# A change to a kernel

A Trainium2 kernel in Tile. Each change is traced through the code before it is run; then its result is given, and at the end why.

## The inputs

From the reference program:

~~~python
D_MODEL = 2048
BATCH = 1
SEQ = 256
DEPTH = 1
RET_HEADS = 4
RET_HEAD_DIM = 256
RET_WIDTH = RET_HEADS * RET_HEAD_DIM
RET_CHUNK = 128
RET_ROPE_THETA = 10000.0
MOBA_HEADS = 8
MOBA_HEAD_DIM = 128
MOBA_WIDTH = MOBA_HEADS * MOBA_HEAD_DIM
MOBA_BLOCK = 256
MOBA_TOPK = 3
MOBA_Q_CHUNK = 64
ROPE_THETA = 500000.0
ROT_DIM = MOBA_HEAD_DIM // 4
D_FF = 5632
CONV_WIDTH = 3
EPS = 1e-6
IN_SIZES = (RET_WIDTH, RET_WIDTH, RET_WIDTH, RET_WIDTH,
            MOBA_WIDTH, MOBA_WIDTH, MOBA_WIDTH,
            D_MODEL, D_MODEL)
IN_TOTAL = sum(IN_SIZES)
kernel_name = "hybrid_retention_moba_convffn"
_drawn_inputs = setup_inputs
def setup_inputs(seed: int = 0) -> dict:
    key = jax.random.key(seed)
    ks = jax.random.split(key, 14)
    f32 = jnp.float32
    def normal(k, shape, scale):
        return jax.random.normal(k, shape, f32) * scale
    def gain(k, shape):
        return 1.0 + 0.05 * jax.random.normal(k, shape, f32)
    return {
        "x": jax.random.normal(ks[0], (BATCH, SEQ, D_MODEL), f32),
        "attn_norm_w": gain(ks[1], (DEPTH, D_MODEL)),
        "w_in": normal(ks[2], (DEPTH, D_MODEL, IN_TOTAL), D_MODEL ** -0.5),
        "ret_norm_w": gain(ks[3], (DEPTH, RET_WIDTH)),
        "w_ret_up": normal(ks[4], (DEPTH, RET_WIDTH, D_MODEL), RET_WIDTH ** -0.5),
        "w_moba_up": normal(ks[5], (DEPTH, MOBA_WIDTH, D_MODEL), MOBA_WIDTH ** -0.5),
        "w_out": normal(ks[6], (DEPTH, D_MODEL, D_MODEL), D_MODEL ** -0.5),
        "ffn_norm_w": gain(ks[7], (DEPTH, D_MODEL)),
        "w_ffn_up": normal(ks[8], (DEPTH, D_MODEL, 2 * D_FF), D_MODEL ** -0.5),
        "conv_w": normal(ks[9], (DEPTH, CONV_WIDTH, 2 * D_FF), CONV_WIDTH ** -0.5),
        "conv_b": normal(ks[10], (DEPTH, 2 * D_FF), 0.01),
        "w_ffn_down": normal(ks[11], (DEPTH, D_FF, D_MODEL), D_FF ** -0.5),
        "final_norm_w": gain(ks[12], (D_MODEL,)),
    }
def setup_inputs(seed=0):
    import zlib
    import numpy as np
    out = dict(_drawn_inputs(seed))
    spreads = {}
    factors = {'ret_norm_w': 3.491, 'conv_b': 8.0}
    for name, (base, spread) in spreads.items():
        noise = np.random.default_rng([zlib.crc32(name.encode()), seed]).standard_normal(out[name].shape)
        drawn = base * np.exp(spread * noise) if base else spread * noise
        out[name] = __import__('jax').numpy.asarray(drawn.astype(out[name].dtype))
    for name, factor in factors.items():
        out[name] = (out[name] * factor).astype(out[name].dtype)
    return out
~~~

## The kernel

This version passes the check below. Parts that the changes do not touch are left out, as marked.

~~~python
import functools
from contextlib import ExitStack
import numpy as np
import concourse.bass as bass
import concourse.tile as tile
from concourse import mybir
from concourse._compat import with_exitstack
F32 = mybir.dt.float32
F32R = mybir.dt.float32r
AF = mybir.ActivationFunctionType
OP = mybir.AluOpType
AX = mybir.AxisListType
PSUM = bass.MemoryType.PSUM
P = 128
S = 256
NT = S // P
D = 2048
KD = D // P
RH, RD = 4, 256
MH, MD = 8, 128
DFF = 5632
NFB = DFF // P
CW = 512
# ... lines 24 to 26 left out
NVEC = V_CONV + 4 * 2 * NFB
RAW_BUFS, PART_BUFS = 4, 4
def pieces_in():
    rw, mw = RH * RD, MH * MD
    rq, rk, rv, rg = 0, rw, 2 * rw, 3 * rw
    mq = 4 * rw
    mk, mv = mq + mw, mq + 2 * mw
    gr = mq + 3 * mw
    gm = gr + D
    out = []
    for hg in range(2):
        for hp in range(2):
            h = 4 * hg + 2 * hp
            out.append(("mqk", h, [(b + MD * x, MD) for x in (h, h + 1) for b in (mk, mq)]))
            if hp == 0:
                out.append(("mv", hg, [(mv + CW * hg, CW)]))
    for hg in range(2):
        vg = [("rv", hg, [(rv + CW * hg, CW)]), ("rg", hg, [(rg + CW * hg, CW)])]
        qk = [("rqk", h, [(rk + RD * h, RD), (rq + RD * h, RD)]) for h in (2 * hg, 2 * hg + 1)]
        out += qk + vg if hg else vg + qk
    gates = [(("gr", c, [(gr + CW * c, CW)]), ("gm", c, [(gm + CW * c, CW)])) for c in range(D // CW)]
    return out, gates
def plan():
    first, gates = pieces_in()
    groups = [(k, n, "w_in", cols, D) for k, n, cols in first]
    for c in range(D // CW):
        for k, n, cols in gates[c]:
            groups.append((k, n, "w_in", cols, D))
        groups.append(("um", c, "w_moba_up", [(CW * c, CW)], MH * MD))
        groups.append(("ur", c, "w_ret_up", [(CW * c, CW)], RH * RD))
    for c in range(D // CW):
        groups.append(("wo", c, "w_out", [(CW * c, CW)], D))
    for f in range(0, NFB, 2):
        cols = [(b + P * x, P) for x in (f, f + 1) for b in (0, DFF)]
        groups.append(("up", f, "w_ffn_up", cols, D))
    for c in range(D // CW):
        groups.append(("dn", c, "w_ffn_down", [(CW * c, CW)], DFF))
    return groups
SEVEN = ((4, 5, 7, 8, 10, 11, 13, 14, 16, 17), (2, 3, 5, 6, 8, 9, 11, 12, 14, 15))
SEVEN_K = ((0, 1, 2, 3, 4, 5, 6, 7, 8, 9), (4, 5, 6, 7, 2, 3, 8, 9, 0, 1))
IN_PLACE = (4, 7, 10, 13, 16)
SUMS_IN_UP = (6, 10, 12, 16, 20, 24, 28, 32, 36, 38)
SUMS_FROM = {1: (2, "xb2"), 4: (4, "xb1"), 5: (3, "ua"), 6: (5, "xb1"), 7: (6, "q1"), 8: (7, "q1"), 10: (8, "wb"),
# ... lines 70 to 76 stand in the diff
    for i in range(n):
        k = where.index(i) if i in where else rest.pop(0)
        out.append((i in where, [(g, k) for g in first]))
    return out
def middle():
    out = []
    for c in range(D // CW):
        out += paired([("gr", c), ("gm", c)], SEVEN_GATES[c], KD // 2)
        for g in (("um", c), ("ur", c)):
            out += [(False, [(g, k), (g, k + 1)]) for k in (0, 2)]
    for p in range(2):
        out += paired([("wo", 2 * p), ("wo", 2 * p + 1)], SEVEN_OUT[p], KD // 2)
    return out
def down():
    out = []
    for p, where in enumerate(SEVEN):
        c = 2 * p
        rest = list(range(len(where), NFB // 4 * 2))
        for i in range(NFB // 2):
            if p == 1 and i == NFB // 2 - 4:
                for d in (c, c + 1):
                    out += [(False, [(rest[j], d), (rest[j + 1], d)]) for j in (0, 2)]
                break
            k = SEVEN_K[p][where.index(i)] if i in where else rest.pop(0)
            out.append((i in where, [(k, c), (k, c + 1)]))
    return out
@with_exitstack
def block(ctx: ExitStack, tc: tile.TileContext, a):
# ... lines 105 to 107 left out
    rp = ctx.enter_context(tc.tile_pool(name="rp", bufs=1, side="right"))
    wp = ctx.enter_context(tc.tile_pool(name="wp", bufs=1))
    wq = ctx.enter_context(tc.tile_pool(name="wq", bufs=1))
    ps = ctx.enter_context(tc.tile_pool(name="ps", bufs=1, space=PSUM))
    banks = ExitStack()
    spare = {"att": banks.enter_context(tc.tile_pool(name="psa", bufs=1, space=PSUM))}
# ... lines 114 to 122 stand in the diff
    wts = a["wts"]
    n_halves = wts.shape[0]
    at_half, order = {}, []
    for kind, n, _, _, rows in groups:
        at_half[kind, n] = sum(r for *_, r in groups[:len(at_half)]) // 256
    for kind, n, _, _, rows in groups:
        if kind == "gr" and n == 0:
            order += [at_half[g] + k for _, two in middle() for g, k in two]
        if kind == "up" or len(order) < at_half["gr", 0]:
# ... lines 132 to 158 stand in the diff
    def load(n, *some):
        if n < n_halves:
            if n not in raws:
                raws[n] = rp.tile([P, 2 * CW], F32, name="raw", bufs=RAW_BUFS)
            if n - 1 in ready:
                nc.sync.dma_start(raws[n][:, :CW], wts[order[n], :, :CW])
                nc.sync.dma_start(raws[n][:, CW:], differences[ready[n - 1], :, 3 * CW:])
# ... lines 166 to 171 stand in the diff
                parts[n] = [wp.tile([P, 2 * CW], F32R, name=x, bufs=PART_BUFS) for x in ("whi", "wlo")]
            for w in some or spans(n):
                split2(parts[n][0][:, w], parts[n][1][:, w], raws[n][:, w])
            if not some or some[0] == spans(n)[-1]:
                raws.pop(n)
                load(n + RAW_BUFS)
    def split2(hi, lo, full, scale=None):
        if scale is None:
            nc.scalar.activation(hi, full, AF.Copy)
            nc.vector.tensor_sub(lo, full, f32(hi))
        else:
            nc.scalar.activation(hi, full, AF.Copy, scale=scale)
            nc.vector.scalar_tensor_tensor(lo, full, scale, f32(hi), op0=OP.mult, op1=OP.subtract)
    stream, between = [], []
    def mm(out, a, b, to=between, **kw):
        to.append(lambda: nc.tensor.matmul(out, a, b, **kw))
# ... lines 188 to 199 left out
    def flip(out, full):
        between.append(lambda: nc.tensor.transpose(out, full, ident))
    def issue():
        middle = len(stream) // 2
        for one_mm in stream[:middle] + between + stream[middle:]:
# ... lines 205 to 211 left out
    def second_pair():
        if "up" not in spare:
            banks.close()
            spare.pop("att")
            spare["up"] = banks.enter_context(tc.tile_pool(name="psu", bufs=1, space=PSUM))
        return spare["up"].tile([P, 2, 512], F32, name="acc2", bufs=2)
    def pair(ap):
        return ap.rearrange("p (a t) -> p a t", a=2)
    def twice(ap):
        return ap[:, None, :].to_broadcast([ap.shape[0], 2, ap.shape[1]])
# ... lines 222 to 228 left out
    def across(r):
        t = att("across")
        for j in range(NT):
# ... lines 232 to 234 left out
    def spawn(task, *args, after=0):
        def stages():
            for _ in range(after):
                yield
            rest = task(*args)
            if rest is not None:
                yield from rest
        tasks.append(stages())
    def run_tasks():
        for g in list(tasks):
            try:
                next(g)
            except StopIteration:
                tasks.remove(g)
# ... lines 249 to 253 left out
    mhalf = sb.tile([P, NT], F32, name="mhalf")
    nc.gpsimd.memset(mhalf, -0.5)
    xtiles = []
    for i, n in enumerate((4, 4, 2, 6)):
        x = px.tile([P, n, 2, S], F32R, name=f"xb{i}", bufs=1)
        xtiles += [x[:, j:j + 2] for j in range(0, n, 2)]
    xb = [xtiles[k // 2][:, k % 2] for k in range(KD)]
    xh, xl = [[x[:, i, :] for x in xb] for i in range(2)]
    ot = {k: px.tile([P, 8, S], F32R, name="ot" + k) for k in ("rh", "rl", "mh", "ml")}
    orows = a["out"].rearrange("(t p) d -> p t d", p=P)
    xrows = a["x"].rearrange("(t p) d -> p t d", p=P)
    p0 = pool(right, "p0", "right")
    p1 = pool(left, "p1")
    k1 = {}
    big = {}
    xts, big["xt"] = {}, {}
    def load_x(k, n=4):
        if k % 8 == 0:
            x = big["xt"][k // 8] = wq.tile([P, 2, D // 2], F32, name="xt", tag=f"q{k // 8}", bufs=1)
# ... lines 273 to 275 left out
    def part_x(k):
        for j in range(k, min(k + 2, KD)):
            split2(xh[j], xl[j], xts[j // 4][:, j % 4, :], vec[:, V_ATTN + j:V_ATTN + j + 1])
            if k == 0:
                part(0, spans(0)[j])
    def setup():
        cst = {}
        def fetch(*names):
            for name in names:
                p = a[name].shape[0]
                cst[name] = p0.tile([p, a[name].shape[1]], F32, name=name)
                nc.sync.dma_start(cst[name], a[name])
        for _ in range(3):
            yield
        sums = p0.tile([P, NT, 2], F32, name="sums")
# ... lines 291 to 315 left out
        nc.vector.reduce_sum(ss, sums, axis=AX.X)
# ... lines 317 to 330 left out
    def keep_v(fulls, vh, vl):
        for t, full in enumerate(fulls):
            split2(vh[:, t], vl[:, t], full.rearrange("p (h d) -> p h d", h=vh.shape[2]), k1["r1"][:, t:t + 1])
    swap16 = [(i + 16) % 32 for i in range(32)]
    def summed(acc, name):
        full = p1.tile([P, 2, S], F32, name=name, tag="full", bufs=2)
# ... lines 337 to 339 left out
    def moba(full, h):
        sw = p1.tile([32, 2, S], F32, name="sw", tag="tmp", bufs=2)
        nc.vector.stream_shuffle(sw, full[:32], swap16)
        nc.vector.tensor_mul(full, full, twice(k1["mcos"]))
        nc.vector.tensor_mul(sw, sw, twice(k1["msin"]))
        nc.vector.tensor_add(full[:32], full[:32], sw)
        yield
        both = p1.tile([P, 2, 2, S], F32R, name="mkq", tag="kq", bufs=4)
        kh, kl = both[:, 0], both[:, 1]
        split2(kh, kl, full)
        yield
# ... lines 351 to 353 left out
        yield
        st = p1.tile([P, 3, 2], F32, name="st", bufs=2)
        pe = p1.tile([P, 384], F32, name="pe", bufs=2)
        rows = (slice(0, P), slice(P, 384))
        own = s[:, :512].rearrange("p (t k) -> p t k", k=S)[:, :, :P]
        nc.vector.tensor_add(own, own, twice(k1["mask"]))
        for t, w in enumerate(rows):
            nc.vector.tensor_reduce(st[:, 0, t:t + 1], s[:, w], axis=AX.X, op=OP.max, negate=True)
        nc.vector.tensor_scalar_mul(st[:, 1, :], st[:, 0, :], MD ** -0.5)
        yield
        for t, w in enumerate(rows):
            nc.scalar.activation(pe[:, w], s[:, w], AF.Exp, scale=MD ** -0.5, bias=st[:, 1, t:t + 1],
                                 accum_out=st[:, 2, t:t + 1])
        ri = p1.tile([P, 2], F32, name="ri", bufs=2)
        nc.vector.reciprocal(ri, st[:, 2, :])
        for t, w in enumerate(rows):
            nc.vector.tensor_scalar_mul(pe[:, w], pe[:, w], ri[:, t:t + 1])
        yield
# ... lines 372 to 375 left out
        yield
        th = p1.tile([P, 384], F32R, name="th", bufs=2)
        tl = p1.tile([P, 384], F32R, name="tl", bufs=2)
        split2(th, tl, pt[:, :384])
        yield
        o = att("o")
        vh, vl = now["mv", h // 4]
        v = [[x[:, t, h % 4, :] for x in (vh, vl)] for t in range(NT)]
        mm3(o[:, :S], *v[0], th[:, :S], tl[:, :S], True, False)
        mm3(o[:, P:S], *v[1], th[:, S:], tl[:, S:], False, True)
        yield
        split2(ot["mh"][:, h, :], ot["ml"][:, h, :], o[:, :S])
    def retention(fulls, h):
        hv = slice((h % 2) * RD, (h % 2 + 1) * RD)
        hs, ls = [], []
        for full in fulls:
            b = p1.tile([P, 2, S], F32, name="rb", tag="tmp", bufs=2)
            for i in range(2):
                nc.vector.tensor_mul(b[:, i, :], full[:, 1 - i, :], k1["rsin"][:, i, :])
            nc.vector.tensor_mul(full, full, twice(k1["rcos"]))
            nc.vector.tensor_add(full, full, b)
        yield
        for full in fulls:
            both = p1.tile([P, 2, 2, S], F32R, name="rkq", tag="kq", bufs=4)
            hs.append(both[:, 0])
            ls.append(both[:, 1])
            split2(hs[-1], ls[-1], full)
        yield
# ... lines 404 to 409 left out
        yield
        full = p1.tile([P, 384], F32, name="sd", tag="pe", bufs=2)
        nc.vector.tensor_mul(full[:, :S], s[:, :S], k1["decay"][:, h, :])
        rest = p1.tile([P, 2, P], F32, name="rest", bufs=1)
        nc.vector.tensor_mul(rest, pair(s[:, S:]), twice(k1["decay"][:, h, :P]))
        nc.vector.tensor_add(full[:, S:], rest[:, 0, :], rest[:, 1, :])
        yield
        th = p1.tile([P, 384], F32R, name="rth", tag="th", bufs=2)
        tl = p1.tile([P, 384], F32R, name="rtl", tag="tl", bufs=2)
        split2(th, tl, full)
        for _ in range(5 if h == 2 else 1):
            yield
        vh, vl = now["rv", h // 2]
        o = att("ro")
        v = [[x[:, t, h % 2, :] for x in (vh, vl)] for t in range(NT)]
        mm3(o[:, :RD], th[:, :P], tl[:, :P], *v[0], True, True)
        mm3(o[:, RD:], th[:, P:S], tl[:, P:S], *v[0], True, False)
        mm3(o[:, RD:], th[:, S:], tl[:, S:], *v[1], False, True)
        yield
        ss = p1.tile([P, NT], F32, name="rss", bufs=2)
        on = p1.tile([P, NT, RD], F32, name="on", **({"tag": "full", "bufs": 2} if h == 3 else {"bufs": 1}))
        for t in range(NT):
            nc.scalar.activation(on[:, t, :], o[:, t * RD:(t + 1) * RD], AF.Square, accum_out=ss[:, t:t + 1])
        r = rsqrt("rr", ss, RD)
        for _ in range(1 + h // 2):
            yield
        gate = now["rg", h // 2]
        for t in range(NT):
            nc.vector.scalar_tensor_tensor(on[:, t, :], o[:, t * RD:(t + 1) * RD], r[:, t:t + 1], gate[:, t, hv],
                                           op0=OP.mult, op1=OP.mult)
        yield
        tr = att("tr")
        for i in range(2):
            for t in range(NT):
                w = slice(i * P, (i + 1) * P)
                flip(tr[:, i * S + t * P:i * S + (t + 1) * P], on[:, t, w])
        yield
        ks = [(2 * h + i, tr[:, i * S:(i + 1) * S], vec[:, V_RET + 2 * h + i:V_RET + 2 * h + i + 1]) for i in range(2)]
        for k, full, w in ks:
            nc.scalar.activation(ot["rh"][:, k, :], full, AF.Copy, scale=w)
# ... lines 450 to 455 stand in the diff
                w = slice((2 * b + i) * P, (2 * b + i + 1) * P)
                for t in range(NT):
                    flip(two[b][:, i * S + t * P:i * S + (t + 1) * P], full[:, t, w])
        yield
        for b in range(2):
            k = 4 * c + 2 * b
# ... lines 462 to 467 stand in the diff
                    split2(xh[k + i], xl[k + i], two[b][:, i * S:(i + 1) * S],
                           vec[:, V_FFN + k + i:V_FFN + k + i + 1])
    def x2_half(pool_x, tag):
        return pool_x.tile([P, NT, 2 * CW], F32, name="x2", tag=tag, bufs=1)
    def x2_of(c, n=1):
        return big["x2"][c // 2][:, :, c % 2 * CW:(c % 2 + n) * CW]
    def squares(c):
        x2 = x2_of(c)
        for t in range(NT):
            nc.scalar.activation(big["junk"], x2[:, t, :], AF.Square, accum_out=big["ss2"][:, t, c:c + 1])
    def second_norm():
        ss = sb.tile([P, NT], F32, name="ss2t")
        nc.vector.reduce_sum(ss, big["ss2"], axis=AX.X)
        r = rsqrt("r2", ss, D)
        yield
        b = across(r)
        yield
        big["r2b"] = sb.tile([P, S], F32, name="r2b")
        nc.vector.tensor_copy(big["r2b"], b)
    def ffn_slot(f):
        if f < 8:
            return ot["rh"][:, f, :], ot["rl"][:, f, :]
        if f < 16:
            return ot["mh"][:, f - 8, :], ot["ml"][:, f - 8, :]
        return big["gh"][:, f - 16, :], big["gl"][:, f - 16, :]
    def ffn(acc, f):
# ... lines 494 to 497 left out
        nc.vector.tensor_mul(u[:, :, 2:], y, twice(big["r2b"]))
        yield
        cv = [vec[:, V_CONV + 4 * (f + j * NFB):V_CONV + 4 * (f + j * NFB) + 4] for j in range(2)]
# ... lines 501 to 506 left out
        yield
# ... lines 508 to 510 left out
        yield
        split2(*ffn_slot(f), g)
    def finish(acc, t, more):
# ... lines 514 to 520 left out
        if more is None:
# ... lines 522 to 524 left out
        for i, v in enumerate(pieces):
            nc.vector.tensor_add(v, more[i], v)
            sq = flat(big["got"][1])[:, (2 * t + i) * half:(2 * t + i + 1) * half]
# ... lines 528 to 547 left out
    def opened(kind, n):
        if kind in ("mv", "rv"):
            if kind == "mv":
                now[kind, n] = [ot["m" + x][:, 4 * n:4 * n + 4, :].rearrange("p h (t d) -> p t h d", t=NT) for x in "hl"]
            else:
                now[kind, n] = [ot["r" + x][:, 4 * n:4 * n + 4, :].rearrange("p (h t) d -> p t h d", t=NT) for x in "hl"]
        elif kind == "rg":
            now[kind, n] = p1.tile([P, NT, CW], F32, name="gate", bufs=1)
        if kind == "rv" and n == 1:
# ... lines 557 to 573 stand in the diff
            if kind == "mv":
                both = p1.tile([P, NT, CW], F32, name="vfull", tag="gate", bufs=1)
                fulls = [both[:, t, :] for t in range(NT)]
            else:
                fulls = [p1.tile([P, CW], F32, name="vfull", tag="full", bufs=2) for _ in range(NT)]
            for t, full in enumerate(fulls):
                nc.scalar.activation(full, acc[:, t, :], AF.Copy)
            spawn(keep_v, fulls, *now[kind, n], after=0 if kind == "rv" else 1 if n else 3)
        elif kind == "rg":
            for t in range(NT):
                nc.scalar.activation(now[kind, n][:, t, :], acc[:, t, :], AF.Silu, scale=k1["r1"][:, t:t + 1])
        elif kind == "mqk":
            for x, t in enumerate((acc, more)):
                spawn(moba, summed(t, "mfull"), n + x, after=5 + x if n == 0 else 2 * x)
        elif kind == "rqk":
            spawn(retention, [summed(t, "rfull") for t in (acc, more)], n)
        elif kind == "up":
# ... lines 591 to 596 stand in the diff
                big["wb"] = pf.tile([P, 2, CW], F32, name="room", tag="wb", bufs=1)
                ua, ub = (pf.tile([P, n * S + 4], F32, name=x, bufs=1) for x, n in (("ua", 4), ("ub", 6)))
                y1, u1 = ua[:, :2 * S], ua[:, 2 * S:]
                u0, y0 = ub[:, :2 * S + 4], ub[:, 2 * S + 4:4 * S + 4]
# ... lines 601 to 607 left out
    idle = p1.tile([P, 2, S], F32, name="idle", tag="tmp", bufs=2)
    nc.vector.memset(idle[:, 0, :], 0.0)
    t = att("idle")
    for _ in range(5):
# ... lines 612 to 627 left out
    def wide_products(accs, k0, halves, nk, blocks):
        tiles = [(k0 + 2 * h + j, hl, b, slice(j * CW + b * P, j * CW + (b + 1) * P))
                 for h, hl in enumerate(halves) for j in range(2) for b in blocks]
        for kt, (hi, _), b, w in tiles:
            mm(accs[b], hi[:, w], xb[kt], start=kt == 0, stop=False, to=stream)
        for kt, (_, lo), b, w in tiles:
            mm(accs[b][:, :S], lo[:, w], xh[kt], start=False, stop=kt == nk - 1, to=stream)
    def seven_parts(n, tt, th, tl):
        r, q = raws.pop(n), raws.pop(n + 1)
        b11, b21, b12, b22 = r[:, :CW], r[:, CW:], q[:, :CW], q[:, CW:]
        for i in range(2):
            parts[n + i] = [wp.tile([P, 2 * CW], F32R, name=x, bufs=PART_BUFS) for x in ("whi", "wlo")]
        nc.vector.tensor_sub(tt[0], b22, b21)
        nc.vector.tensor_sub(b22, b22, b12)
        nc.vector.tensor_sub(tt[1], b12, tt[0])
# ... lines 643 to 655 stand in the diff
        f = 2 * k
        if kind in ("gr", "gm"):
            return [xtiles[k][:, :, x, :] for x in range(2)]
        if kind in ("um", "ur", "wo"):
            tiles = [big["m" + x][f // 4] if kind == "wo" else ot[kind[1] + x] for x in "hl"]
            if kind == "wo":
                f %= 4
            return [x[:, f:f + 2, :] for x in tiles]
        if f < 16:
            x = "rm"[f // 8]
            return ot[x + "h"][:, f % 8:f % 8 + 2, :], ot[x + "l"][:, f % 8:f % 8 + 2, :]
        return big["gh"][:, f - 16:f - 14, :], big["gl"][:, f - 16:f - 14, :]
    def sums_tile(pool_k, tag):
        return pool_k.tile([P, 2, 4, P], F32R, name="s", tag=tag, bufs=1)
    def gate_sums(k):
        if k % 2 == 0:
            big.setdefault("sums", []).append(wq.tile([P, 2, 2, 4, P], F32R, name="s", tag=f"q{k // 2}", bufs=1))
        return big["sums"][k // 2][:, k % 2]
    def seven_sums(k, out, kind="dn"):
        ah, al = two_blocks(k, kind)
        room = big["room"]
        x, sums = room[0].rearrange("p (k t) -> p k t", k=2), room[1].rearrange("p (i t) -> p i t", i=4)
        nc.vector.tensor_add(x, f32(ah), f32(al))
        nc.vector.tensor_add(sums[:, 0, :], x[:, 0, P:], x[:, 1, P:])
        nc.vector.tensor_sub(sums[:, 2, :], x[:, 1, P:], x[:, 1, :P])
        nc.vector.tensor_sub(sums[:, 1, :], sums[:, 0, :], x[:, 1, :P])
        nc.vector.tensor_sub(sums[:, 3, :], x[:, 0, :P], sums[:, 1, :])
        big["s", kind, k] = out
        hi, lo = out[:, 0], out[:, 1]
        nc.scalar.activation(hi, sums, AF.Copy)
        nc.vector.tensor_sub(lo, sums, f32(hi))
    def get_sums(k, tag):
        if tag in ("xb1", "q1"):
            if k % 2 == 0:
                big[tag] = (px if tag == "xb1" else wq).tile([P, 2, 2, 4, P], F32R, name="s", tag=tag, bufs=1)
            s = big[tag][:, k % 2]
        else:
            s = sums_tile(px if tag == "xb2" else big["pf"], tag)
        big["s", "dn", k] = s
        nc.sync.dma_start(f32(s).rearrange("p a i t -> p (a i t)"), sums_kept[k])
    def get_differences(j):
        n = sevens[j] if j < len(sevens) else None
        if n in ready:
            nc.sync.dma_start(flat(big["got"][j % 2]), differences[ready[n], :, :3 * CW])
    def split_differences(j, th, tl):
        split2(th, tl, big["got"][j % 2])
        get_differences(j + 2)
    def seven_products(xs, sums, t124, accs, halves):
# ... lines 704 to 707 left out
        ss = [[sums[:, x, i, :] for x in range(2)] for i in range(4)]
        t1, t2, t4 = t124
# ... lines 710 to 712 left out
    def plain_products(two, xs_of, accs, halves):
        some = []
        for (k, j), (hi, lo) in zip(two, halves):
            xs = xs_of(k)
            for kk in range(2):
                w = slice(kk * CW, (kk + 1) * CW)
                some += [(accs.bank((t, j)), functools.partial(accs.edges, (t, j)),
                          *(x[:, kk, t * P:(t + 1) * P] for x in xs), hi[:, w], lo[:, w]) for t in range(NT)]
        all3(some)
    class Banks:
        def __init__(self, main, extra, slots):
            self.main, self.extra, self.left = main, extra, {}
            for seven, two in slots:
                keys = [(0, 0), (0, 1), (1, 0), "e0", "e1", "e2", "e3"] if seven else [
                    (t, j) for j in two for t in range(NT) for _ in range(2)]
# ... lines 728 to 730 left out
        def bank(self, key):
            if isinstance(key, str):
# ... lines 733 to 741 left out
    def gathered(banks_of, c, v):
        e = [banks_of.bank(f"e{i}") for i in range(4)]
        (x11, x12), (x21, x22) = [[x2_of(c + j)[:, t, :] for j in range(2)] for t in range(NT)]
        nc.scalar.activation(v, e[2], AF.Copy)
        nc.vector.tensor_add(x11, e[0], x11)
        nc.vector.tensor_add(v, e[0], v)
        nc.vector.tensor_add(x12, x12, v)
        nc.vector.tensor_add(x12, e[1], x12)
        yield
        nc.vector.tensor_add(v, e[3], v)
        nc.vector.tensor_add(x21, x21, v)
        nc.vector.tensor_add(x22, x22, v)
        nc.vector.tensor_add(x22, e[1], x22)
    def gates_gathered(banks_of, sr, sm):
        e = [banks_of.bank(f"e{i}") for i in range(4)]
        nc.scalar.activation(sr[:, 0, :], e[0], AF.Copy)
        nc.vector.tensor_add(sm[:, 0, :], e[2], sr[:, 0, :])
        nc.vector.tensor_add(sr[:, 1, :], e[3], sm[:, 0, :])
        nc.vector.tensor_add(sm[:, 1, :], e[1], sr[:, 1, :])
        nc.vector.tensor_add(sm[:, 0, :], e[1], sm[:, 0, :])
    def gates_done(banks_of, sr, sm):
        for j, out in enumerate((sr, sm)):
            for t in range(NT):
                nc.vector.tensor_add(out[:, t, :], banks_of.bank((t, j)), out[:, t, :])
                nc.scalar.activation(out[:, t, :], out[:, t, :], AF.Sigmoid, scale=k1["r1"][:, t:t + 1])
    def times(two, out):
        for t in range(NT):
            nc.vector.tensor_mul(out[:, t, :], two[t], out[:, t, :])
    def summed_up(two, c):
        for t in range(NT):
            x2 = x2_of(c)[:, t, :]
            nc.vector.tensor_add(x2, two[t], x2)
# ... lines 774 to 782 stand in the diff
            if out:
                q = i - 48
            kind = two[0][0][0]
            if i == 0:
                at = Banks([fa, fb], [], [(sv, (0, 1)) for sv, _ in slots[i:i + 8]])
            elif i == 4:
                z = [att("z") for _ in range(4)]
                fc, r = z[:2], [z[3], z[2]]
                at.extra = [fc[0], *r, fc[1]]
            elif not out and q == 0:
                at = Banks([fa, fb], [fc[0], *r, fc[1]], [(sv, (0, 1)) for sv, _ in slots[i:i + 8]])
            elif not out and q in (8, 10):
                at = Banks([r if q == 8 else fa], [], [(False, (0, 0))] * 2)
            elif out and q % 8 == 0:
                at = Banks(*(([fc, r], fa + fb) if q else ([fa, fb], fc + r)),
# ... lines 798 to 803 stand in the diff
            if out and q in (3, 4, 8, 9):
                h, t = q // 8, (q - 3) % 5
                nc.sync.dma_start(big["x2"][h][:, t, :], xrows[:, t, 2 * CW * h:2 * CW * (h + 1)])
            if out and q % 8 == SEVEN_OUT[q // 8][-1] + 2:
                for _ in gather:
                    pass
                if q > 8:
                    turned = [flips(x2_of(j), bank, j, False)
                              for j, bank in enumerate((fa, fb))]
                    for g in turned:
                        next(g)
            elif out and q == 15:
                for g in turned:
                    for _ in g:
                        pass
            elif not out and q == SEVEN_GATES[c][-1] + 1:
                gates_gathered(at, sr, sm)
# ... lines 821 to 839 stand in the diff
                nc.vector.tensor_add(sr, sr, sm)
                last_sr = sr
# ... lines 842 to 853 stand in the diff
                        spawn(flips, last_sr, fc, c - 1, True)
                elif q == 10:
                    times(r, sm)
                if q == 7:
# ... lines 858 to 864 stand in the diff
                        summed_up(bank, j)
                        spawn(squares, j, after=1)
            run_tasks()
            halves = [parts.pop(2 * slot + h) for h in range(2)]
            if seven:
                k = two[0][1]
                seven_products(two_blocks(k, kind), big["s", "wo" if out else "gr", k], t124, at, halves)
            else:
# ... lines 873 to 881 stand in the diff
        for j in (2, 3):
            spawn(squares, j)
        spawn(second_norm, after=1)
        return slot
    def added(acc, c, squares=True):
        x3 = x2_of(c)
        nc.vector.tensor_add(x3, acc, x3)
        if squares:
            yield
            for t in range(NT):
                nc.scalar.activation(acc[:, t, :], x3[:, t, :], AF.Square, accum_out=big["ss3"][:, t, c:c + 1])
    def weighted(c, n):
        x3 = x2_of(c, n)
        wf = big["wf"][:, c * CW:(c + n) * CW]
        nc.vector.tensor_mul(x3, x3, wf[:, None, :].to_broadcast([P, NT, n * CW]))
    def down_slots(slot):
        slots = down()
# ... lines 899 to 905 stand in the diff
        done = 0
        for i, (seven, where) in enumerate(slots):
            p, q = divmod(i, per)
            if p == 0 and q == 3:
                tiles[1] = [second_pair(), second_pair()]
            if q == 0:
                at = Banks([two_of(x) for x in tiles[p]], [], [
                    (sv, [d - 2 * p for _, d in two]) for sv, two in slots[p * per:(p + 1) * per - 2 * p]])
            if q == 3 - p:
                at.extra = [y for x in tiles[1 - p] for y in two_of(x)]
            n = 2 * (slot + 1)
            next_seven = i + 1 < len(slots) and slots[i + 1][0]
# ... lines 918 to 924 stand in the diff
                part(n + 1)
                if next_seven and not seven:
                    split_differences(done, th, tl)
            if i == 3:
                big["got"][1] = big["pf"].tile([P, 3, CW], F32, name="got", tag="ub", bufs=1)
                get_differences(1)
            if i in SUMS_FROM:
                get_sums(*SUMS_FROM[i])
            if p == 0 and q == 1:
                big["x2"] = [x2_half(px, "xb0"), None]
            if i in RELOADS:
                h, t = divmod(RELOADS.index(i), 2)
                if h and not t:
                    big["x2"][1] = x2_half(px, "xb1")
                nc.sync.dma_start(big["x2"][h][:, t, :], orows[:, t, 2 * CW * h:2 * CW * (h + 1)])
            if q == SEVEN[p][-1] + 1:
                spawn(gathered, at, 2 * p, v)
            if p == 1 and q == WEIGHTS_AT:
                big["wf"] = wq.tile([P, NT, 2 * CW], F32, name="wf", tag="q1", bufs=1)
# ... lines 944 to 954 left out
            halves = [parts.pop(2 * slot + h) for h in range(2)]
            if seven:
                k = where[0][0]
                seven_products(two_blocks(k), big["s", "dn", k], t124, at, halves)
                issue()
            elif p == 1 and q >= per - 2:
                if q == per - 2:
                    held = list(zip(where, halves))
                else:
                    held += zip(where, halves)
                    for t in range(NT):
                        acc = tiles[0][t][:, 0, :]
                        whole = len(held) - t
                        for h, ((k, d), (hi, lo)) in enumerate(held[:whole]):
# ... lines 969 to 973 left out
                        for (k, d), (hi, lo) in held[whole:]:
                            for b, out in enumerate(ends):
# ... lines 976 to 981 left out
            else:
                plain_products([(k, d - 2 * p) for k, d in where], two_blocks, at, halves)
                issue()
            if next_seven and seven:
                split_differences(done, th, tl)
            done += next_seven
            slot += 1
            if p == 0 and q == per - 1:
                assert not tasks, len(tasks)
                for d in range(2):
                    spawn(added, tiles[0][d], d)
    def products(kind, n, act, accs, kc, halves, tokens, nk):
        if len(accs) == 4:
            if kind == "up" and n > 0:
                wide_products(accs, 4 * kc, halves, nk, range(4))
            elif slot < 3:
                for h in range(2):
                    wide_products(accs, 4 * kc + 2 * h, halves[h:h + 1], nk, range(4))
            else:
                for blocks in ((0, 1), (2, 3)):
                    wide_products(accs, 4 * kc, halves, nk, blocks)
            return
        for h, (hi, lo) in enumerate(halves):
            for j in range(2):
                kt = 4 * kc + 2 * h + j
                begin, end = kt == 0, kt == nk - 1
                xs = [x[kt] for x in act]
                w = slice(j * CW, (j + 1) * CW)
                for t in tokens:
                    tok = slice(t * P, (t + 1) * P)
# ... lines 1012 to 1017 stand in the diff
        if kind in ("gr", "gm", "um", "ur", "wo", "dn"):
            continue
        nk = rows // P
        act = opened(kind, n)
        two_banks = second_pair if kind == "up" and n % 4 else first_pair
        acc = two_banks()
        accs = [acc[:, t, :] for t in range(NT)]
        more = two_banks() if kind in ("mqk", "rqk", "up") else None
        if more is not None:
            accs += [more[:, t, :] for t in range(NT)]
        for kc in range(nk // 4):
# ... lines 1029 to 1035 stand in the diff
            if kind == "up" and n == 2:
                h, t = divmod(kc, 2)
                nc.sync.dma_start(orows[:, t, 2 * CW * h:2 * CW * (h + 1)], big["x2"][h][:, t, :])
            if kind == "up" and n in SUMS_IN_UP and kc in (1, 3):
                k = SUMS_IN_UP.index(n)
                if kc == 3:
                    nc.sync.dma_start(sums_kept[k], f32(big["s4"]).rearrange("p a i t -> p (a i t)"))
                else:
# ... lines 1044 to 1058 stand in the diff
            slot += 1
        closed(kind, n, acc, more)
    assert slot == down_at and not makers
    big["t"] = px.tile([P, 6, CW], F32R, name="t", tag="xb3", bufs=1)
    down_slots(slot)
    assert not tasks and not between
    right.close()
    left.close()
    banks.close()
def stream(inputs):
    out = []
    for _, _, name, cols, rows in plan():
        w = inputs[name].reshape(rows, -1)
        w = np.concatenate([w[:, c:c + n] for c, n in cols], axis=1)
        out.append(w.reshape(rows // 256, 2, P, CW).transpose(0, 2, 1, 3).reshape(-1, P, 2 * CW))
# ... lines 1074 to 1093 left out
def kernel(**inputs):
# ... lines 1095 to 1101 left out
    conv = conv.reshape(4, 2 * NFB, P).transpose(2, 1, 0).reshape(P, -1)
    ins = {
        "wts": stream(arr),
        "x": x,
        "xT": x.T.reshape(KD, P, S).transpose(1, 0, 2),
# ... lines 1107 to 1122 left out
~~~

## The check

Each version is built for the chip and then run in the instruction-level simulator with its race detector on. The run must end, and the outputs must be finite and agree with the reference within bounds. A version can fail by a data race, a semaphore race, a deadlock, NaN or inf, wrong values, a read of memory that it has not written, or a refusal by the build. The simulator fills memory that was never written with NaN and refuses most reads of bytes that still belong to an earlier tile. Tile gives a tile its slot at its first write; tiles of one tag take their slots in the order in which the code first writes them, while other ready work may be reordered; a deadlock over slots is found when the kernel is built.

## Change 1, to the kernel above

~~~diff
--- before.py
+++ after.py
@@ -70,7 +70,9 @@
              11: (9, "wa"), 31: (0, "xb2"), 32: (1, "ua")}
 RELOADS, WEIGHTS_AT = (9, 12, 33, 34), 11
 PAD = 8
-SEVEN_GATES, SEVEN_OUT = ((4, 6), (0, 2, 4, 6), (0, 2, 4, 6), (0, 2, 4, 6)), ((3, 5), (2, 4))
+SEVEN_GATES, SEVEN_OUT = ((4, 5, 6),) + ((0, 2, 4, 5, 6),) * 3, ((3, 5), (2, 4))
+GATES_AT, SUMS_AT_ONCE = 56, (4, 14, 16, 26, 28, 38, 40)
+PREPARED_AT = (6, 7, 19, 23, 27, 31, 34, 35, 39, 43, 47)
 def paired(first, where, n):
     rest = list(range(len(where), n))
     out = []
@@ -114,9 +116,11 @@
     px = ctx.enter_context(tc.tile_pool(name="px", bufs=1))
     left, right = ExitStack(), ExitStack()
     dr = ctx.enter_context(tc.tile_pool(name="dr", bufs=1, space=bass.MemoryType.DRAM))
+    above = ExitStack()
     ctx.enter_context(tc.manual_schedule())
     def pool(stack, name, side="left"):
         return stack.enter_context(tc.tile_pool(name=name, bufs=1, side=side))
+    rt = pool(above, "rt", "right")
     def f32(ap):
         return ap.bitcast(F32)
     raws, parts = {}, {}
@@ -132,27 +136,30 @@
             order += range(at_half[kind, n], at_half[kind, n] + rows // 256)
     order += [at_half["dn", c] + k for _, two in down() for k, c in two]
     down_at = n_halves // 2 - NFB
-    ready = [i for i, (seven, _) in enumerate(down()) if seven and i not in IN_PLACE]
-    ready = {2 * (down_at + i): j for j, i in enumerate(ready)}
+    ready = [GATES_AT + i for i, (seven, two) in enumerate(middle())
+             if seven and two[0][0][0] == "gr" and i not in SUMS_AT_ONCE]
+    assert len(ready) == len(PREPARED_AT)
+    ready += [down_at + i for i, (seven, _) in enumerate(down()) if seven and i not in IN_PLACE]
+    ready = {2 * i: j for j, i in enumerate(ready)}
     differences = dr.tile([len(ready), P, 4 * CW], F32, name="differences")
     sums_kept = dr.tile([len(SUMS_IN_UP), P, 2 * CW], F32, name="sums_kept")
     def flat(tile):
         return tile.rearrange("p a b -> p (a b)")
-    def make_ready(j):
+    def make_ready(j, b, waits):
         n = next(n for n, i in ready.items() if i == j)
-        b = wq.tile([P, 4, CW], F32, name="b", tag=f"q{j % 2}", bufs=1)
-        for h in range(2):
-            nc.sync.dma_start(flat(b[:, 2 * h:2 * h + 2, :]), wts[order[n + h]])
-        for _ in range(3):
-            yield
-        nc.vector.tensor_sub(b[:, 1:4:2, :], twice(b[:, 3, :]), b[:, 1:3, :])
-        yield
-        nc.vector.tensor_sub(b[:, 2, :], b[:, 2, :], b[:, 1, :])
-        yield
-        nc.vector.tensor_sub(b[:, 0, :], b[:, 0, :], b[:, 2, :])
-        yield
-        yield
-        nc.sync.dma_start(differences[j], flat(b))
+        def fetch():
+            for h in range(2):
+                nc.sync.dma_start(flat(b[:, 2 * h:2 * h + 2, :]), wts[order[n + h]])
+        steps = [
+            fetch,
+            lambda: nc.vector.tensor_sub(b[:, 1:4:2, :], twice(b[:, 3, :]), b[:, 1:3, :]),
+            lambda: nc.vector.tensor_sub(b[:, 2, :], b[:, 2, :], b[:, 1, :]),
+            lambda: nc.vector.tensor_sub(b[:, 0, :], b[:, 0, :], b[:, 2, :]),
+            lambda: nc.sync.dma_start(differences[j], flat(b))]
+        for step, wait in zip(steps, waits + (0,)):
+            step()
+            for _ in range(wait):
+                yield
     def spans(n):
         step = CW if n < 1 else 2 * CW
         return [slice(c, c + step) for c in range(0, 2 * CW, step)]
@@ -166,6 +173,21 @@
                 return
             for w in some or spans(n):
                 nc.sync.dma_start(raws[n][:, w], wts[order[n], :, w])
+    got = []
+    def get_gate(j):
+        if j < len(PREPARED_AT):
+            if j < 2:
+                got.append(rt.tile([P, 4, CW], F32, name="got", tag=("pa", "pb")[j], bufs=1))
+            nc.sync.dma_start(flat(got[j % 2][:, :3, :]), differences[j, :, :3 * CW])
+    def split_gate(n, th, tl):
+        j = ready[n]
+        full = got[j % 2][:, :3, :]
+        if isinstance(th, list):
+            for i in range(3):
+                split2(th[i], tl[i], full[:, i, :])
+        else:
+            split2(th, tl, full)
+        get_gate(j + 2)
     def part(n, *some):
         if n < n_halves:
             if n not in parts:
@@ -450,6 +472,13 @@
         for k, full, w in ks:
             nc.vector.scalar_tensor_tensor(ot["rl"][:, k, :], full, w, f32(ot["rh"][:, k, :]),
                                            op0=OP.mult, op1=OP.subtract)
+    def renew_x():
+        x = px.tile([P, 6, 2, S], F32R, name="xb3", bufs=1)
+        for j in range(3):
+            xtiles[5 + j] = x[:, 2 * j:2 * j + 2]
+        for k in range(10, KD):
+            xb[k] = xtiles[k // 2][:, k % 2]
+            xh[k], xl[k] = xb[k][:, 0, :], xb[k][:, 1, :]
     def flips(full, two, c, gates):
         for b in range(2):
             for i in range(2):
@@ -462,6 +491,7 @@
             if gates:
                 if len(big["mh"]) == c:
                     big["mh"].append(big["pm"].tile([P, 4, S], F32R, name="mgh3", tag="room", bufs=1))
+                    big["ml"].append(big["pm"].tile([P, 4, S], F32R, name="mgl3", tag="g4", bufs=1))
                 split2(*(big["m" + x][c][:, 2 * b:2 * b + 2, :] for x in "hl"), pair(two[b]))
             else:
                 for i in range(2):
@@ -557,17 +587,17 @@
             right.close()
             big["pg"] = pool(right, "pg", "right")
         return xh, xl
-    def gated():
-        return [big["pg"].tile([P, NT, CW], F32, name="s" + x, bufs=1 + (x == "r")) for x in "rm"]
+    def gated(c):
+        return [big[pg].tile([P, NT, CW], F32, name=name, bufs=1) for pg, name in (
+            ("pg" if c % 2 == 0 else "pg2", f"sr{c % 2}"), ("pg", "sm"))]
     def middle_pool():
         assert not tasks, len(tasks)
         left.close()
         pm = big["pm"] = pool(left, "pm")
+        big["pg2"] = pool(right, "pg2", "right")
         for x in "hl":
-            big["m" + x] = [pm.tile([P, 4, S], F32R, name=f"mg{x}{c}") for c in range(4 - (x == "h"))]
+            big["m" + x] = [pm.tile([P, 4, S], F32R, name=f"mg{x}{c}") for c in range(3)]
         big["room"] = two_of(pm.tile([P, 2, CW], F32, name="room"))
-        big["tt"] = pm.tile([P, 3, CW], F32, name="tt")
-        big["junk"] = pm.tile([P, CW], F32, name="junk")
         big["th"], big["tl"] = (pm.tile([P, 3, CW], F32R, name="t" + x) for x in "hl")
     def closed(kind, n, acc, more):
         if kind in ("mv", "rv"):
@@ -591,6 +621,8 @@
             if n == 0:
                 assert not tasks, len(tasks)
                 left.close()
+                right.close()
+                above.close()
                 pf = big["pf"] = pool(left, "pf")
                 big["gh"], big["gl"] = (pf.tile([P, NFB - 16, S], F32R, name="g" + x) for x in "hl")
                 big["s4"] = sums_tile(pf, "wa")
@@ -643,13 +675,16 @@
         nc.vector.tensor_sub(tt[2], b11, tt[1])
         split2(*parts[n], r)
         split2(*parts[n + 1], q)
-        if isinstance(th, list):
+        if len(tt) == 3:
+            th, tl = [turned_round(x if isinstance(x, list) else three(x)) for x in (th, tl)]
             for one in zip(th, tl, tt):
                 split2(*one)
         else:
             split2(th, tl, tt[3])
         for i in range(2):
             load(n + i + RAW_BUFS)
+    def turned_round(x):
+        return [x[1], x[2], x[0]]
     def three(tile):
         return [tile[:, x, :] for x in range(3)]
     def two_blocks(k, kind="dn"):
@@ -774,9 +809,10 @@
     def middle_slots(slot):
         slots = middle()
         fa, fb = two_of(first_pair()), two_of(first_pair())
-        sr, sm = gated()
+        sr, sm = gated(0)
         t124 = [two_of(p1.tile([P, 2, CW], F32R, name="t", tag="kq", bufs=4)) for _ in range(3)]
         th, tl = [list(x) for x in zip(*t124)]
+        t124 = turned_round(t124)
         for i, (seven, two) in enumerate(slots):
             c, q = divmod(i, 12)
             out = i >= 48
@@ -798,6 +834,9 @@
                            [(sv, (0, 1)) for sv, _ in slots[i:i + 8]])
             if out and q == 3:
                 right.close()
+                po = pool(right, "po", "right")
+                big["junk"] = po.tile([P, CW], F32, name="junk")
+                v = po.tile([P, CW], F32, name="v")
                 big["x2"] = [x2_half(wq, f"q{i}") for i in range(2)]
                 for k in ("ss2", "ss3"):
                     big[k] = sb.tile([P, NT, 4 + (k == "ss3")], F32, name=k)
@@ -821,19 +860,22 @@
             if i == 8:
                 middle_pool()
                 th, tl = big["th"], big["tl"]
-                t124 = list(zip(three(th), three(tl)))
+                t124 = turned_round(list(zip(three(th), three(tl))))
             n = 2 * (slot + 1)
             if q == 0 and seven:
                 times(r, sr)
-            if i + 1 < len(slots) and slots[i + 1][0]:
-                if i < 8:
-                    tt = [p1.tile([P, CW], F32, name="tt", tag=x, bufs=2) for x in ("tmp", "tmp", "full")]
+            if i + 1 < len(slots) and slots[i + 1][0] and n not in ready:
+                if out:
+                    tt = got[0][:, :3, :]
+                    tt = turned_round(three(tt)) + [tt]
                 else:
-                    tt = three(big["tt"]) + [big["tt"]]
+                    tt = [got[0][:, 3, :], got[1][:, 3, :], big["room"][0]]
                 seven_parts(n, tt, th, tl)
             else:
                 part(n)
                 part(n + 1)
+                if n in ready and not seven:
+                    split_gate(n, th, tl)
             if i and q == 0:
                 if not seven:
                     times(r, sr)
@@ -842,12 +884,15 @@
                 if out:
                     spawn(flips, sr, fc, c - 1, True, after=1)
                 else:
-                    sr, sm = gated()
+                    sr, sm = gated(c)
             if not out:
-                if c == 1 and q == 2:
-                    seven_sums(3, big["sums"][1][:, 1], "gr")
+                if c == 0 and q in (1, 9, 10):
+                    k = (1, 9, 10).index(q) + 2
+                    seven_sums(k, gate_sums(k) if k < 4 else sums_tile(big["pm"], "g4"), "gr")
                 if c == D // CW - 1 and q >= 10:
-                    seven_sums(q - 10, sums_tile(big["pm"], f"s{q - 8}"), "wo")
+                    if q == 10:
+                        big["out"] = px.tile([P, 3, 2, 4, P], F32R, name="s", tag="xb3", bufs=1)
+                    seven_sums(q - 10, big["out"][:, q - 10], "wo")
                 if q == 8:
                     gates_done(gates, sr, sm)
                     if c:
@@ -858,7 +903,7 @@
                     gates = at
             else:
                 if q % 8 == SEVEN_OUT[q // 8][-1] + 1:
-                    gather = gathered(at, q // 8 * 2, big["pm"].tile([P, CW], F32, name="v", bufs=1))
+                    gather = gathered(at, q // 8 * 2, v)
                     next(gather)
                 if q == 8:
                     for j, bank in enumerate((fa, fb)):
@@ -873,9 +918,12 @@
                 js = (0, 0) if two[0][0] == two[1][0] else (0, 1)
                 plain_products([(k, j) for (_, k), j in zip(two, js)], lambda k: two_blocks(k, kind), at, halves)
             issue()
+            if n in ready and seven:
+                split_gate(n, th, tl)
             slot += 1
             if not out and q == 11:
                 r, fa, fb, fc = fa, fb, fc, r
+        renew_x()
         for j, bank in ((2, fc), (3, r)):
             summed_up(bank, j)
             spawn(flips, x2_of(j), bank, j, False, after=j - 2)
@@ -899,7 +947,7 @@
         per = len(slots) // 2
         tiles = [[first_pair(), first_pair()], None]
         th, tl = [big["t"][:, x:x + 3, :] for x in (0, 3)]
-        t124 = [list(zip(three(th), three(tl)))[x] for x in (1, 2, 0)]
+        t124 = turned_round(list(zip(three(th), three(tl))))
         room = wq.tile([P, 4, CW], F32, name="got", tag="q0", bufs=1)
         v = room[:, 3, :]
         big["got"] = [room[:, :3, :], None]
@@ -918,7 +966,7 @@
             if next_seven and n not in ready:
                 assert not seven
                 full = big["got"][done % 2]
-                seven_parts(n, [three(full)[x] for x in (1, 2, 0)] + [full], th, tl)
+                seven_parts(n, turned_round(three(full)) + [full], th, tl)
                 get_differences(done + 2)
             elif i + 1 < len(slots):
                 part(n)
@@ -1012,6 +1060,9 @@
                     mm3(accs[t], xs[0][:, tok], xs[1][:, tok], hi[:, w], lo[:, w], begin, end, to=stream)
     sevens = [2 * (down_at + i) for i, (seven, _) in enumerate(down()) if seven]
     slot, makers = 0, []
+    fetched_at = {}
+    for j, at in enumerate(PREPARED_AT):
+        fetched_at[max(at - 3, PREPARED_AT[j - 2] + 2 if j > 1 else 0)] = j
     for kind, n, _, _, rows in groups:
         if kind == "gr" and n == 0:
             slot = middle_slots(slot)
@@ -1029,7 +1080,7 @@
             for h in range(2):
                 part_x(4 * slot + 4 + 2 * h)
                 part(2 * slot + 2 + h)
-            if kind == "rg" and n == 1 and kc > 0:
+            if kind == "rg" and n == 1 and kc in (1, 2):
                 if kc == 1:
                     big["room"] = [p1.tile([P, CW], F32, name="room", tag=x, bufs=2) for x in ("tmp", "full")]
                 seven_sums(kc - 1, gate_sums(kc - 1), "gr")
@@ -1044,15 +1095,24 @@
                     big["room"] = two_of(big["wb"])
                     seven_sums(k, big["s4"])
             run_tasks()
+            if slot in fetched_at:
+                j = fetched_at[slot]
+                b = rt.tile([P, 4, CW], F32, name="b", tag=("pa", "pb")[j % 2], bufs=1)
+                makers.append(make_ready(j, b, (PREPARED_AT[j] - slot, 0, 0, 1)))
             if kind == "up":
                 j, at = divmod(2 * n + kc - 8, 5)
+                j += len(PREPARED_AT)
                 if at == 0 and j in ready.values():
-                    makers.append(make_ready(j))
-                for one in list(makers):
-                    if next(one, makers) is makers:
-                        makers.remove(one)
-                if n == NFB - 2 and kc > 1:
-                    get_sums(kc - 2, ("wb", "wa")[kc - 2])
+                    b = wq.tile([P, 4, CW], F32, name="b", tag=f"q{j % 2}", bufs=1)
+                    makers.append(make_ready(j, b, (3, 1, 1, 2)))
+            for one in list(makers):
+                if next(one, makers) is makers:
+                    makers.remove(one)
+            if slot == GATES_AT - 1:
+                get_gate(0)
+                get_gate(1)
+            if kind == "up" and n == NFB - 2 and kc > 1:
+                get_sums(kc - 2, ("wb", "wa")[kc - 2])
             halves = [parts.pop(2 * slot + h) for h in range(2)]
             products(kind, n, act, accs, kc, halves, range(NT), nk)
             issue()
~~~

### Trace

1. The diff, hunk by hunk.
 - `SEVEN_GATES` becomes (4,5,6) and three times (0,2,4,5,6). `GATES_AT`, `SUMS_AT_ONCE` and `PREPARED_AT` are new.
 - Right-side pool `rt` is opened on a new stack `above`. `ready` gains gate entries in front of the down ones. `make_ready` now takes a tile and waits.
 - `get_gate`/`split_gate` prefetch and split prepared differences through tags `pa`/`pb`.
 - `renew_x` makes a second `xb3` tile. `mgl3` takes tag `g4`.
 - `gated(c)` draws on `pg`/`pg2`. `tt` leaves `pm`, `junk` and `v` move to `po`, and `right` and `above` close at the end of up 0.
 - `seven_parts` rotates th/tl when `tt` has three entries. The sums for k=2,3,4 move to middle slots 1,9,10. The "wo" sums move to tag `xb3`.
 - The main loop gains `fetched_at` and early makers. The up makers use `j += len(PREPARED_AT)`, and the maker loop runs in every slot.

2. Does the count of gate entries fit? The gates' seven slots of the middle are 4,5,6, 12,14,16,17,18, 24,26,28,29,30 and 36,38,40,41,42. Removing 4,14,16,26,28,38,40 leaves 5,6,12,17,18,24,29,30,36,41,42, which is eleven, equal to `len(PREPARED_AT)`. The first phase has 4 mqk, 2 mv, 2 rv, 2 rg and 4 rqk groups of four slots each, so `GATES_AT` = 56 is right.

3. Early makers. The keys are 3, 4, 16, 20, 24, 28, then max(31,29)=31, max(32,33)=33, max(36,36)=36, 40 and 44: all distinct. For j=0: fetch at slot 3, three yields, three subtractions at slot 6, store at slot 7. The next `pa` tile is j=2, first written at slot 16. For j=7: `pb` is fetched at 33, and j=5 stored at 32. Tile j=10 stores at 48, before `get_gate(0)` at 55. No slot is wanted while its earlier tile still has an access to come.

4. Is the layout consistent? `make_ready` leaves b1 = b22-b21, b3 = b22-b12, b2 = b12-b1, b0 = b11-b2, so places 0,1,2 hold tt[2], tt[0], tt[1]. `split_gate` copies place i to th[i], and `turned_round` gives t1,t2,t4 = places 1,2,0. `seven_parts` with three entries writes tt[0] to th[1], tt[1] to th[2] and tt[2] to th[0]. With four entries `tt = turned_round(three(tt)) + [tt]` gives the same placing. These agree.

5. Is `th` overwritten too early? At i=4, a seven slot, n is ready, so `split_gate` comes after `issue()`. At i=11, not seven, it comes before the products, and those products do not read `th`. The order of code is right and Tile tracks the write after read.

6. `room` at i=1 and i=3: the p1 tiles of tags `tmp` and `full` are first written at slot 53. Retention of head 3 writes `on` (tag `full`) at slot 54. The two `vfull` tiles before them end in `keep_v` at slot 52, so `room` and `on` take one slot each. No later tile of either tag precedes i=3 in the printed code, so nothing waits on itself here.

7. Sums: k=2 is made at i=1 and read at i=6. k=3 and k=4 are made at 9 and 10, and read at 17 and 18. `g4` holds k=4 until i=42, and `mgl3` is written at i=50. `big["out"]` in `xb3` is first written at i=46, after the last gate product with that x at i=43. Its last read is i=60, and `renew_x` follows the loop. All have their writer first.

8. Pools: `sr` for c=3 is read by `flips` at i=49, and `right.close()` comes at i=51. `po` lies above `rt`, and up 0 closes `right`, then `above`, in stack order. `junk` is used by `squares`, which `assert not tasks` ends before the closing. Several tile sizes are left out, so a space total cannot be formed.

9. The up makers: `j, at = divmod(2 * n + kc - 8, 5)`, then `j += len(PREPARED_AT)`, then `if at == 0 and j in ready.values()`. What happens for small n? The up values of n are 0, 2, 4, and so on.
 - n=0, kc=0,1,2: -8,-7,-6 give at = 2,3,4, so nothing.
 - n=0, kc=3: -5 gives divmod (-1, 0), so at = 0 and j = -1+11 = 10.
 - n=2: -4..-1 give at = 1..4, so nothing.
 - n=4, kc=0: 0 gives j = 11, the intended first one.
 Before the change j = -1 was in no `ready.values()`, and that membership test closed the case. Now 10 is a gate entry, so the test lets it through.

10. What does the stray maker write? `b = wq.tile(..., tag=f"q{j % 2}", bufs=1)` is tag `q0`. The maker loop follows in the same slot, so `fetch` issues two sync DMAs into `b` at up n=0, kc=3. Who holds `q0`? `big["x2"] = [x2_half(wq, f"q{i}") for i in range(2)]` was taken at out slot q=3. Its half 0 is still read at up n=2, kc=0 and 1: `nc.sync.dma_start(orows[:, t, ...], big["x2"][h][:, t, :])`. No line between replaces `big["x2"]`.

11. Can the slot be freed? Tag `q0` has one buffer. `b` gets it only when every accessor of `x2` half 0 has finished, among them the two stores at n=2. Those stores come later in the code on the same sync queue, under `tc.manual_schedule()`. The fetch waits for the stores and the stores stand behind the fetch. This depends on no timing. The following up slots' weight loads stand behind it on that queue as well.

12. Could the maker be harmless if it were admitted? It would recompute entry 10 with the same values, so values are not the issue. The slot wait comes first.

13. Weighing: the layout, prefetch, sums and early makers close by the lines named. The shifted index at up n=0, kc=3 is a fault certain on every schedule: a tile of tag `q0` is first written while `x2` still has reads to come. The forecast is that the build will find a deadlock over slots. A lack of space is the only rival that could come sooner, and no printed line shows it.

Verdict before the run: it deadlocks (chance of passing: 4 in 100).

### Result

The version deadlocked.

~~~text
DeadlockException: Deadlock detected!
Tile b_6159 (needed by I-6160, InstDMACopy from kernel.py::152) is waiting for a slot of tag 'q0' of pool 'wq' (bufs=1); all of that tag's slots are held by x2_5421.
If the tiles on a line above must be live at the same time, raise bufs= for their tag or give some of them another tag.
  line 1179, in kernel: with tile.TileContext(nc) as tc:
~~~

## Trying a fix

Steps 9 to 11 found it: `b_6159` is the stray maker's tile for index 10, `x2_5421` is half 0 of `x2` in tag `q0` of `wq`. `divmod(...)` followed by `j += len(PREPARED_AT)` let -1 through. The up makers must admit only down entries, from 11 on; the early makers' indices need no guard.

~~~diff
--- before.py
+++ after.py
@@ -1103,5 +1103,5 @@
                 j, at = divmod(2 * n + kc - 8, 5)
                 j += len(PREPARED_AT)
-                if at == 0 and j in ready.values():
+                if at == 0 and j >= len(PREPARED_AT) and j in ready.values():
                     b = wq.tile([P, 4, CW], F32, name="b", tag=f"q{j % 2}", bufs=1)
                     makers.append(make_ready(j, b, (3, 1, 1, 2)))
~~~

At up n=0, kc=3 the index 10 is refused. Index 11 starts at n=4, kc=0 in `q1`, behind the `x2` stores of n=2. Indices 11 to 25 alternate the two tags seven slots at a time, ten slots apart per tag; the last starts at up slot 78 and stores at 85 of 87, so `makers` ends empty. What remains is a fault that the deadlock hid, in left-out lines or the new prefetch of gates. Chance of passing: 84 in 100.

The patched version passed the check.

The run confirms that the deadlock is gone and that no second fault stood behind it in the check; the patched version was not run on a chip. The patch cures the fault. It refuses only the unwanted maker for index 10 and gives up no part of the change. Apart from step 6's slot 54 for `on`, the forecast's slot numbers follow from the printed code; the run did not test them singly.

## Why change 1 failed

The rule that decides the case: a slot frees only after its holder's last access, so under `tc.manual_schedule()` a tile whose first write stands in front of that access on the same queue can never get it. The rule rests on the message and the code. Before the change the same arithmetic gave -1, which is in no entry of `ready`, so no maker began before n=4, kc=0.

On a chip. The build stops while the instructions are being ordered, so no program exists and nothing reaches a chip.

The trace in hindsight. The forecast of the trace was right. Step 9 decided it, and steps 10 and 11 gave the holder and the stores behind the fetch.

One false phrase, in step 1: "The sums for k=2,3,4 move to middle slots 1,9,10". Only k=2 and k=3 move; k=4 is new, since the old `SEVEN_GATES` used four sums, k=0 to 3.

Step 6's slot 54 for `on` rests on left-out lines of `retention`. Step 8 formed no space total; the patched version, with the same pools, settles that doubt and agrees with the closings of steps 3 to 7.

To carry over. When an offset is added to an index that a membership test also guards, run the loop's first trips including negative results: check that values formerly rejected do not land on newly added entries. For each one admitted, find who still holds the tag its tile takes.
